# A change to a kernel

A Trainium2 kernel in raw Bass. Each change is traced through the code before it is run; then its result is given, and at the end why.

## The inputs

From the reference program:

~~~python
D_MODEL = 1024
BATCH = 1
SEQ = 512
DEPTH = 2
CHUNK = 64
Q_BLOCK = 128
RMS_EPS = 1e-6
ROPE_BASE = 10000.0
RET_HEADS = 8
RET_QK_DIM = D_MODEL // RET_HEADS
RET_V_DIM = 2 * RET_QK_DIM
RET_QK_WIDTH = RET_HEADS * RET_QK_DIM
RET_WIDTH = RET_HEADS * RET_V_DIM
RET_IN = 2 * RET_QK_WIDTH + 2 * RET_WIDTH
MLA_HEADS = 8
MLA_NOPE = 128
MLA_ROPE = 64
MLA_V = 128
MLA_WIDTH = MLA_HEADS * MLA_V
Q_LORA = 384
KV_LORA = 256
MLA_IN = Q_LORA + MLA_WIDTH
N_A_LAYERS = DEPTH // 2
N_B_LAYERS = DEPTH - N_A_LAYERS
CONV_WIDTH = 3
N_HEADS = 8
HEAD_DIM = D_MODEL // (2 * N_HEADS)
V_HEAD_DIM = 2 * HEAD_DIM
QK_WIDTH = N_HEADS * 2 * HEAD_DIM
V_WIDTH = N_HEADS * V_HEAD_DIM
D_FF = ((8 * D_MODEL // 3 + 127) // 128) * 128
PLE_DIM = 256
N_BUCKETS = 32
MAX_DISTANCE = 128
EPS = 1e-6
_drawn_inputs = setup_inputs
def setup_inputs(seed=0):
    out = dict(first_inputs(seed))
    for name, value in second_inputs(seed + 1).items():
        if name != "x":
            out[name + "_2"] = value
    return out
def setup_inputs(seed=0):
    import zlib
    import numpy as np
    out = dict(_drawn_inputs(seed))
    spreads = {}
    factors = {'g_q_lat': 3.591,
     'g_post_b': 3.555,
     'g_pre_ple_2': 19.901,
     'g_post_mix_2': 3.103,
     'g_post_ffn_2': 3.372,
     'g_post_ple_2': 3.399,
     'g_kv_2': 3.153,
     'g_subln_2': 4.283}
    for name, (base, spread) in spreads.items():
        noise = np.random.default_rng([zlib.crc32(name.encode()), seed]).standard_normal(out[name].shape)
        drawn = base * np.exp(spread * noise) if base else spread * noise
        out[name] = __import__('jax').numpy.asarray(drawn.astype(out[name].dtype))
    for name, factor in factors.items():
        out[name] = (out[name] * factor).astype(out[name].dtype)
    return out
~~~

## The kernel

This version passes the check below. Parts that the changes do not touch are left out, as marked.

~~~python
import math
import numpy as np
import concourse.bass as bass
from concourse import mybir
F32 = mybir.dt.float32
F32R = mybir.dt.float32r
I32 = mybir.dt.int32
ALU = mybir.AluOpType
ACT = mybir.ActivationFunctionType
AXX = mybir.AxisListType.X
P = 128
KD = 8
# ... lines 13 to 24 left out
D0 = 8192
# ... lines 26 to 35 left out
def rope_q(h):
    return tuple(192 * (h + i // 32 % 2) + 128 + 32 * (i // 64) + i % 32 for i in range(128))
def nope_q(h):
    return tuple(range(192 * h, 192 * h + 128))
# ... lines 40 to 110 left out
def weight_order():
    out = []
    def tile(name, c, K):
        out.extend((name, k, c) for k in range(K))
# ... lines 115 to 141 left out
    for h in range(1, 8):
        tile("w_in_a", h, KD)
        tile("w_in_a", h + 8, KD)
        pair("w_in_a", (16 + 2 * h, 17 + 2 * h), KD)
        tile("w_in_a", 32 + 2 * h, KD)
# ... lines 147 to 161 stand in the diff
            if h < 7:
                tile("w_uq", rope_q(h + 1), 3)
        if h < 7:
            tile("w_uk", h + 1, 2)
            tile("w_uq", nope_q(h + 1), 3)
# ... lines 167 to 199 left out
BLOCK = {b: i for i, b in enumerate(ORDER) if b is not None}
# ... lines 201 to 205 left out
class Counts:
    def __init__(self):
        self.value, self.n, self.handles = {}, {}, None
    def begin(self, handles):
        self.n, self.handles = {}, handles
    def tick(self, sem, *events, by=1):
        self.n[sem] = self.n.get(sem, 0) + by
        if self.handles is None:
            for e in events:
                self.value[e] = (sem, self.n[sem])
            return None, by
        return self.handles[sem], by
    def at(self, *event):
        if self.handles is None:
            return None, 1
        sem, n = self.value[event]
        return self.handles[sem], n
# ... lines 223 to 228 left out
class Slot:
    def __init__(self, ap):
        self.ap, self.tenant = ap, None
class Ring:
    def __init__(self, slots):
        self.slots, self.n = list(slots), 0
    def next(self):
        b = self.slots[self.n % len(self.slots)]
        self.n += 1
        return b
class Net:
# ... lines 240 to 242 left out
        self.tick, self.at = self.c.tick, self.c.at
        self.alloc()
        self.place, self.prior, self.smalls, self.smn, self.nheld = {}, {}, {}, 0, 0
        self.y_tenants = {}
        self.plan()
    def alloc(self):
# ... lines 249 to 254 left out
        self.FR = sb("FR", 8192 + 23040, F32R)
        self.MK = self.FR[:, D0 + 22528:D0 + 22784]
        self.X = sb("X", 4096, F32)
        self.R = sb("R", 512, F32)[:, :]
        self.R2 = sb("R2", 512, F32)[:, :]
# ... lines 260 to 268 left out
        self.acc = sb("acc", 512, F32)
        self.bank = [Slot(ctx.enter_context(nc.psum_tensor(f"pb{i}", [P, 512], F32))[:, :]) for i in range(8)]
        self.tmps = [Slot(self.T[:, 512 * i:512 * i + 512]) for i in range(6)]
        self.Y = [self.FD[:, 512 * m:512 * m + 512] for m in range(8)]
        self.y_slots = [Slot(y) for y in self.Y]
        fr, fd = self.fr, self.fd
        self.ret_qk = [fr(D0 + 512 * i, 512) for i in range(4)]
        self.ret_v = fr(D0 + 2048, 2048)
        self.ret_s = fr(D0 + 4096, 2560)
        self.ret_z = fr(D0 + 6656, 16384)
        self.ret_tab = fd(0, 1024)
        self.ret_dec = [fd(1024 + 512 * i, 512) for i in range(2)]
# ... lines 281 to 293 stand in the diff
        self.onehot, self.rb = self.FD[0:33, 4096:4736], self.FD[0:33, 4736:4744]
        self.ffn_at = {"ffn0": [D0 + 512 * i for i in range(2 * NF)],
                       "ffn1": [512 * i for i in range(16)] + [D0 + 512 * i for i in range(12)]
                       + [D0 + 14336 + 512 * i for i in range(16)]}
        self.kept = [fd(4096, 512), fd(4608, 512), self.R2]
        self.dif_qz = fr(0, 8192)
        self.dif_pt = fr(D0, 4096)
        self.dif_k = [fr(D0 + 4096 + 1024 * i, 1024) for i in range(2)]
        self.dif_v = [fr(XAT["dif"] + 2048 * i, 2048) for i in range(2)]
# ... lines 303 to 305 left out
    def fr(self, o, n):
        return self.FR[:, o:o + n]
# ... lines 308 to 311 left out
    def xin(self, at):
        if at == "steps":
            return lambda part, k: self.fr(D0 + 1024 * k + 512 * part, 512)
        return lambda part, k: self.fr(at + part * 4096 + 512 * k, 512)
# ... lines 316 to 319 left out
        if key not in self.smalls:
# ... lines 321 to 326 left out
        if key not in self.smalls:
# ... lines 328 to 330 left out
    def seat(self, slot, *key):
        self.place[key], self.prior[key] = slot.ap, slot.tenant
        slot.tenant = key
# ... lines 334 to 360 left out
        tmp = self.tmp
# ... lines 362 to 384 left out
    def plan_ret(self):
        self.tmp = Ring(self.tmps)
        tmp, seat, bank = self.tmp, self.seat, self.bank
        pr, sr = Ring(bank[0:3]), Ring(bank[3:5])
# ... lines 389 to 400 left out
        for h in range(8):
# ... lines 402 to 413 left out
            if h < 7:
                for p in range(2):
                    seat(pr.next(), "ret", "v", h + 1, p)
                for e in range(2):
                    seat(pr.next(), "ret", "g", h + 1, e)
                    seat(tmp.next(), "t", "ret", "g", h + 1, e)
        self.ring = Ring(bank[0:6])
        self.plan_out("ret", self.ring, lambda: turn(7))
    def plan_lat(self):
        tmp, seat, bank = self.tmp, self.seat, self.bank
        self.plan_entry("lat")
        seat(tmp.next(), "t", "lat", "mask")
        for m in range(2):
            seat(tmp.next(), "t", "lat", "kv", m)
# ... lines 428 to 431 left out
        for m in range(3):
            seat(tmp.next(), "t", "lat", "cq", m)
        pr = Ring([bank[6]] + [self.ring.next() for _ in range(6)] + [bank[7]])
        for m in range(8):
            seat(pr.next(), "lat", "g", m)
            if m == 1:
# ... lines 438 to 454 stand in the diff
                seat(tm.next(), "t", "lat", x, h)
        def head(what, h):
            seat(pr.next(), "lat", what, h)
            seat(tm.next(), "t", "lat", what, h)
        def value(h):
            for p in range(2):
                seat(pr.next(), "lat", "v", h, p)
        def scores(h, i):
            seat(srg.next(), "lat", "s", h, i)
            seat(probs.next(), "t", "lat", "s", h, i)
        def turn(h, i):
            seat(ptr.next(), "lat", "t", h, i)
# ... lines 467 to 476 stand in the diff
            if after and not even:
                rope(h + 1)
            elif after:
                head("k", h + 1)
            if h:
# ... lines 482 to 492 left out
            if h and even:
                value(h)
# ... lines 495 to 504 left out
        seat = self.seat
        self.ring = pr = Ring(self.bank[0:6])
        self.plan_entry("mix")
        own, self.tmp = self.tmp, Ring(self.tmps + self.y_slots)
# ... lines 509 to 518 left out
        self.tmp = own
        self.y_tenants["mix"] = [y.tenant for y in self.y_slots]
        self.plan_out("mix", pr)
    def plan_ffn(self, s, L):
        seat, pr = self.seat, self.ring
        self.plan_entry(s)
        own, self.tmp = self.tmp, Ring(self.tmps + self.y_slots)
        tmp = self.tmp
# ... lines 527 to 541 left out
        self.tmp = own
        self.y_tenants[s] = [y.tenant for y in self.y_slots]
        self.plan_out(s, pr)
    def plan_ple(self, s):
        seat, pr = self.seat, self.ring
# ... lines 547 to 572 left out
    def plan_dif(self):
        seat, bank = self.seat, self.late_banks + self.bank[6:8]
# ... lines 575 to 579 left out
        pr, srg, ptr = Ring(bank[0:2]), Ring(bank[2:5]), Ring(bank[5:7])
        self.extra = [Slot(self.fd(4096, 512)), Slot(self.fd(4608, 512)), Slot(self.R2), Slot(self.acc[:, :])]
        own, self.tmp = self.tmp, Ring(self.tmps + self.extra)
        tmp = self.tmp
        def key(h):
            seat(pr.next(), "dif", "k", h)
            seat(tmp.next(), "t", "dif", "k", h)
        def value(c, p):
            seat(pr.next(), "dif", "v", c, p)
# ... lines 589 to 608 left out
        for h in range(8):
# ... lines 610 to 614 left out
            if h == 7:
                seat(bank[1], "dif", "o", 0)
                pr = Ring(bank[0:1])
# ... lines 618 to 637 left out
        self.tmp = own
# ... lines 639 to 656 left out
    def hi_to(self, act, block):
        while self.n_hi <= min(block // UNIT + AHEAD, NUNITS - 1):
            u = self.n_hi
            src, hi, _ = self.unit(u)
            if u == 0:
                hi, src = hi[:, 512:1024], src[:, 512:1024]
            act.wait_ge(*self.at("load", u))
            if u >= RING:
                act.wait_ge(*self.at("unit", u - RING))
            act.activation(hi, src, ACT.Copy).then_inc(*self.tick("w_hi", ("w_hi", u)))
            self.n_hi += 1
    def lo_to(self, dve, block):
        while self.n_lo <= min(block // UNIT + AHEAD, NUNITS - 1):
            u = self.n_lo
            src, hi, lo = self.unit(u)
            if u == 0:
                src, hi, lo = [x[:, 512:1024] for x in (src, hi, lo)]
            dve.wait_ge(*self.at("w_hi", u))
            dve.tensor_tensor(lo, src, hi.bitcast(F32), ALU.subtract).then_inc(*self.tick("w_lo", ("w_lo", u)))
            self.n_lo += 1
# ... lines 677 to 691 left out
    def pe_tile(self, pe, key, name, c, K, xin, ready=None, between=None):
        for w in self.freed(*key):
            pe.wait_ge(*w)
        for k in range(K):
# ... lines 696 to 699 left out
            done = [("pe", *key)] if k == K - 1 else []
            m.then_inc(*self.tick("pe_proj", ("unit", u), *done))
            if between and k in between:
                between[k]()
    def pe_wide(self, pe, s, sets, keys, K, ready, between, first=0):
        for k in range(first, K):
            for n, (name, c, xin) in enumerate(sets):
# ... lines 707 to 714 left out
                done = [("pe", *keys[n])] if k == K - 1 else []
                m.then_inc(*self.tick("pe_proj", ("unit", u), *done))
            if k in between:
                between[k]()
    def pe_natural(self, pe, s, h, name, cs, K, xin, ready=None, halves=range(2), between=None):
        for p in halves:
            for w in self.freed(s, "v", h, p):
                pe.wait_ge(*w)
            for t in (2 * p, 2 * p + 1):
                sl = slice(128 * t, 128 * t + 128)
                out = self.place[s, "v", h, p][:, 256 * (t % 2):256 * (t % 2) + 256]
                for k in range(K):
# ... lines 727 to 731 left out
                    done = [("pe", s, "v", h, p)] if k == K - 1 and t % 2 else []
                    m.then_inc(*self.tick("pe_proj", ("unit", u), *done))
# ... lines 734 to 755 left out
    def pe_sums(self, pe, key, ready, more=(), p=None):
# ... lines 757 to 770 left out
    def pe_spread(self, pe, key, p=None):
# ... lines 772 to 778 left out
        m.then_inc(*self.tick("pe_spread", ("spread", *key)))
    def act_spread(self, act, key, to):
        act.wait_ge(*self.at("spread", *key))
        act.activation(to, self.place["spread", *key], ACT.Copy).then_inc(
            *self.tick("r_copy", ("r", *key), ("free", "spread", *key)))
    def dve_rms(self, dve, key, D, out_scale=1.0, p=None):
# ... lines 785 to 792 left out
    def dve_rsqrt(self, dve, key, a, y, done, out_scale=1.0):
# ... lines 794 to 819 left out
    def dve_scaled(self, dve, s, k, p):
        name, base, _, _ = POST[s]
        t, b = self.place["t", s, "z", k], BEFORE[s]
        key, first = (s, "post", p), 8 - SPLIT[b]
        if k == 0:
            dve.wait_ge(*self.at("spread", *key))
# ... lines 826 to 835 left out
        dve.scalar_tensor_tensor(out=part(t, p), in0=part(self.Y[k], p), scalar=self.col(name, base + k),
                                 in1=part(self.place["spread", *key], p), op0=ALU.mult, op1=ALU.mult).then_inc(
            *self.tick("scaled", ("scaled", s, k, p), *read))
    def dve_added(self, dve, s, k, p=None, made=None):
        q = () if p is None else (p,)
        dve.wait_ge(*self.at("scaled", s, k, *(q or made or ())))
        done = [("x", s, k), ("free", "t", s, "z", k)] if p != 0 else []
        dve.tensor_tensor(part(self.xt(k), p), part(self.xt(k), p), part(self.place["t", s, "z", k], p),
                          ALU.add).then_inc(*self.tick("added", ("x", s, k, *q), *done))
    def act_rounded(self, act, s, k, p=None):
        q = () if p is None else (p,)
        for g, (name, base, at) in enumerate(GAINS[s]):
# ... lines 848 to 852 left out
    def act_square(self, act, s, k):
        act.wait_ge(*self.at("x", s, k))
        if k == 0:
            act.activation(self.acc[:, :], self.xt(k), ACT.Square).then_inc(*self.tick("sq", ("acc", s, "x", 0)))
# ... lines 857 to 860 left out
    def dve_square(self, dve, s, k):
        dve.wait_ge(*self.at("sq", s, k))
        dve.wait_ge(*self.at("acc", s, "x", k - 1))
        dve.tensor_tensor(self.acc[:, :], self.acc[:, :], self.place["t", s, "sq", k], ALU.add).then_inc(
# ... lines 865 to 867 left out
        for g, (name, base, at) in enumerate(GAINS[s]):
# ... lines 869 to 994 left out
    def pe_out_end(self, pe, s, first, xin):
        name, K = OUT[s]
        after = [t for t in BEFORE if BEFORE[t] == s][0]
# ... lines 998 to 1000 left out
        for p in range(2):
            for m in halved:
# ... lines 1003 to 1005 left out
                for k in range(K):
# ... lines 1007 to 1009 left out
                    done = ([("pe", *key)] if k == K - 1 else []) + ([("pe", s, "o", 7)] if (p, m, k) == (1, 7, K - 1)
                                                                     else [])
                    i.then_inc(*self.tick("pe_proj", ("unit", u), *done))
# ... lines 1013 to 1016 left out
    def pe_out_steps(self, pe, s, steps, xin, ready):
        name, K = OUT[s]
        for k, m in steps:
# ... lines 1020 to 1026 left out
            done = [("pe", *key)] if k == K - 1 else []
            i.then_inc(*self.tick("pe_proj", ("unit", u), *done))
    def act_out(self, act, s, between, waits):
# ... lines 1030 to 1034 left out
        self.act_kept(act, s, waits)
    def act_kept(self, act, s, waits):
        name, K = OUT[s]
        for w in waits:
            act.wait_ge(*self.at(*w))
        for m in range(8):
            if m >= 4:
                self.hi_to(act, BLOCK[name, K - 1, m] if m < 7 else self.out_lead(s))
            self.act_keep(act, s, m, None if m < 8 - SPLIT[s] else 0)
        self.hi_to(act, BLOCK[name, K - 1, 7])
    def act_keep(self, act, s, m, p=None):
# ... lines 1046 to 1048 left out
        if m == 0:
            act.activation(self.acc[:, :], b, ACT.Square).then_inc(*self.tick("osq", ("acc", s, "y", 0)))
# ... lines 1051 to 1068 left out
    def pool_out(self, pool, s):
        for m in range(1, 7):
            halved = s in SPLIT and m >= 8 - SPLIT[s]
            for p in (range(1 if (s, m) == ("ple1", 6) else 2) if halved else (None,)):
                pool.wait_ge(*self.at("osq", s, m, *(() if p is None else (p,))))
                pool.wait_ge(*self.at("acc", s, "y", m - 1))
                done = [("acc", s, "y", m)] if p is None else []
                done += [("acc", s, "y", m, x) for x in range(2) if p in (None, x)]
                done += [("free", "t", s, "osq", m)] if p != 0 else []
                acc = part(self.acc[:, :], p)
                pool.tensor_tensor(acc, acc, part(self.place["t", s, "osq", m], p), ALU.add).then_inc(
                    *self.tick("acc", *done))
# ... lines 1081 to 1083 left out
    def dve_rope(self, dve, t, key, bank, tab, tabw):
        A, B = self.place["t", t, "A", *key], self.place["t", t, "B", *key]
# ... lines 1086 to 1091 left out
        C, Sn = tab[:, 0:512], tab[:, 512:1024]
        dve.tensor_tensor(A, b, C, ALU.mult)
        dve.tensor_tensor(B[64:128, :], b[0:64, :], Sn[0:64, :], ALU.mult)
        dve.tensor_tensor(B[0:64, :], b[64:128, :], Sn[64:128, :], ALU.mult).then_inc(
            *self.tick("rope_mul", ("rope_mul", t, *key), ("free", *bank)))
    def pool_rope(self, pool, t, key):
        A, B = self.place["t", t, "A", *key], self.place["t", t, "B", *key]
# ... lines 1099 to 1109 stand in the diff
        dve.wait_ge(*self.at(*r))
        if reuse:
            dve.wait_ge(*self.at(*reuse))
        dve.tensor_tensor(g, self.place[bank], self.R, ALU.mult).then_inc(
            *self.tick("gate_in", ("gate_in", s, *key), ("free", *bank)))
        if not later:
            self.dve_gate_out(dve, s, key, g)
    def dve_gate_out(self, dve, s, key, g):
        t = ("t", s, "tanh", *key) if s == "lat" else ("t", s, "g", *key)
        dve.wait_ge(*self.at("tanh", s, *key))
        dve.scalar_tensor_tensor(out=g, in0=self.place[t], scalar=1.0, in1=g, op0=ALU.add, op1=ALU.mult).then_inc(
            *self.tick("gate", ("gate", s, *key), ("free", *t)))
# ... lines 1122 to 1194 left out
    def act_ret(self, act):
        qk, S, Z = self.ret_qk, self.ret_s, self.ret_z
        def qk_out(h, n):
            act.wait_ge(*self.at("rope", "ret", h, n))
# ... lines 1199 to 1214 left out
        def turn(h):
            for e in range(2):
                k = 2 * h + e
                act.wait_ge(*self.at("gated", k))
# ... lines 1219 to 1267 left out
    def dve_ret(self, dve):
        S, Z = self.ret_s, self.ret_z
# ... lines 1270 to 1273 left out
        def gate(h, e, later=False):
# ... lines 1275 to 1316 left out
        def turn(h):
            for e in range(2):
                k, key = 2 * h + e, ("ret", "t", h, e)
                dve.wait_ge(*self.at("pe", *key))
                dve.wait_ge(*self.at("gate", "ret", h, e))
# ... lines 1322 to 1325 left out
                dve.scalar_tensor_tensor(out=self.place["t", "ret", "t", h, e], in0=self.place[key],
                                         scalar=self.gn[:, k:k + 1], in1=self.ret_gate_of(h, e), op0=ALU.mult,
                                         op1=ALU.mult).then_inc(*self.tick("gated", ("gated", k), ("free", *key)))
# ... lines 1329 to 1378 left out
        qk, S, Z = self.ret_qk, self.ret_s, self.ret_z
# ... lines 1380 to 1409 left out
    def sp_ret(self, sp):
        sp.dma_start(self.ret_tab, self.ins["rope_a"][:, :]).then_inc(*self.tick("tables_in", ("tab_in", "ret"), by=16))
# ... lines 1412 to 1440 left out
    def pe_lat(self, pe):
        xin_b, kin, qin = self.xin("steps"), self.lat_in(self.lat_ckv, 2), self.lat_in(self.lat_cq, 3)
        def rope(h):
            self.pe_tile(pe, ("lat", "r", h), "w_uq", rope_q(h), 3, qin, lambda k: ("cq", k))
        def key(h):
            self.pe_tile(pe, ("lat", "k", h), "w_uk", h, 2, kin, lambda k: ("ckv", k))
        def query(h):
            self.pe_tile(pe, ("lat", "q", h), "w_uq", nope_q(h), 3, qin, lambda k: ("cq", k))
        def value(h):
            self.pe_natural(pe, "lat", h, "w_uv", (h, h + 1), 2, kin, lambda k: ("ckv", k))
# ... lines 1451 to 1477 left out
        def values(h):
            v, pt, b = self.lat_v[h // 2 % 2], self.lat_pt, self.place["lat", "pv", h]
# ... lines 1480 to 1490 left out
        def out(group):
            self.pe_out_steps(pe, "lat", LAT_OUT[group], self.lat_zin, lambda k: ("lat_z", k))
        def gate(m):
            self.pe_tile(pe, ("lat", "g", m), "w_in_b", 3 + m, KD, xin_b)
        self.pe_entry(pe, "lat")
        for m in range(8):
# ... lines 1497 to 1511 stand in the diff
            scores(h, 0)
            if after and not even:
                rope(h + 1)
            elif after:
                key(h + 1)
# ... lines 1517 to 1523 left out
            elif not after:
                out("head 7, b")
            scores(h, 2)
            if after:
                query(h + 1)
# ... lines 1529 to 1549 left out
    def act_lat(self, act):
# ... lines 1551 to 1555 left out
        def rope(h):
            self.hi_to(act, BLOCK["w_uq", 2, rope_q(h)])
            q = self.lat_qr[h // 2 % 2]
            act.wait_ge(*self.at("rope", "lat", h))
            if h >= 4:
                act.wait_ge(*self.at("pe", "lat", "s", h - 3, 3))
            act.activation(q[:, 0:512], self.place["t", "lat", "A", h], ACT.Copy).then_inc(
                *self.tick("qr_hi", ("qr_hi", h // 2)))
        def head(what, h, buf):
            act.wait_ge(*self.at("head", what, h))
            if h >= 2:
                act.wait_ge(*self.at("pe", "lat", "s", h - 2, 3))
            act.activation(buf[h % 2][:, 0:512], self.place["t", "lat", what, h], ACT.Copy).then_inc(
                *self.tick("head_hi", ("head_hi", what, h)))
        def key(h):
            self.hi_to(act, BLOCK["w_uk", 1, h])
            head("k", h, self.lat_k)
        def query(h):
            head("q", h, self.lat_qn)
        def value(h):
            self.act_natural(act, "lat", h, self.lat_vdst(h), ("lat", "kv"), ("pe", "lat", "pv", h - 2) if h else None)
            self.hi_to(act, BLOCK["w_uv", 1, h + 1])
# ... lines 1578 to 1597 left out
        def values(h):
            act.wait_ge(*self.at("gated", "lat", h))
            if h == 0:
                act.wait_ge(*self.at("pe", "lat", "g", 7))
            act.activation(self.lat_z[:, 512 * h:512 * h + 512], self.place["t", "lat", "pv", h], ACT.Copy).then_inc(
# ... lines 1603 to 1611 left out
        for m in range(2):
            c = ("t", "lat", "kv", m)
            act.wait_ge(*self.at("latent", "kv", m))
            if m == 0:
                act.activation(self.acc[:, :], self.place[c], ACT.Square).then_inc(*self.tick("sq", ("acc", "kv", 0)))
# ... lines 1617 to 1621 left out
            scaled("g_kv_lat", m, self.place[c], self.lat_ckv[:, 512 * m:512 * m + 512], ("latent", "kv", m), "kv")
        self.hi_to(act, BLOCK["w_in_b", KD - 1, 3])
        for par in range(2):
            act.wait_ge(*self.at("rope", "lat", "kr"))
            act.activation(self.lat_kr[:, 1024 * par:1024 * par + 512], self.place["t", "lat", "A", "kr"], ACT.Copy,
                           scale=self.masks[:, par:par + 1]).then_inc(*self.tick("lat_hi", ("lat_hi", "kr", par)))
        self.hi_to(act, BLOCK["w_in_b", KD - 1, 4])
        for m in range(3):
            scaled("g_q_lat", m, self.place["t", "lat", "cq", m], self.lat_cq[:, 512 * m:512 * m + 512],
                   ("latent", "cq", m), "cq")
        for m in range(8):
            self.hi_to(act, BLOCK["w_in_b", KD - 1, 3 + m])
            if m == 1:
                act.wait_ge(*self.at("sums", "lat", "kv"))
                for i in range(3):
                    c = self.place["t", "lat", "cq", i]
                    act.wait_ge(*self.at("cq", i))
                    if i == 0:
                        act.activation(self.acc[:, :], c, ACT.Square).then_inc(
                            *self.tick("sq", ("acc", "cq", 0), ("free", "t", "lat", "cq", 0)))
                    else:
                        for w in self.freed("t", "lat", "cqsq", i):
# ... lines 1644 to 1659 stand in the diff
            scores(h, 0)
            if after and even:
                key(h + 1)
            if h:
                turn(h - 1, 3)
            if after and not even:
                rope(h + 1)
# ... lines 1667 to 1673 left out
            if after:
                query(h + 1)
            scores(h, 3)
            if after:
                self.hi_to(act, BLOCK["w_uq", 2, nope_q(h + 1)])
# ... lines 1679 to 1685 left out
            if h and even:
                value(h)
            turn(h, 2)
        out("turn")
        turn(7, 3)
        out("values")
# ... lines 1692 to 1698 stand in the diff
            dve.wait_ge(*self.at("lat_hi", what, m))
            dve.scalar_tensor_tensor(out=lo, in0=src, scalar=self.col(name, m), in1=hi.bitcast(F32), op0=ALU.mult,
                                     op1=ALU.subtract).then_inc(*self.tick("lat_lo", *done))
        def latent(what, m, bank):
            t = ("t", "lat", what, m)
# ... lines 1704 to 1707 left out
            dve.tensor_tensor(self.place[t], self.place[bank], self.R, ALU.mult).then_inc(
                *self.tick("latent", ("latent", what, m), ("free", *bank)))
        def rope(h):
            self.lo_to(dve, BLOCK["w_uq", 2, rope_q(h)])
            self.dve_rope(dve, "lat", (h,), ("lat", "r", h), tab, ("tables", "lat", 1))
        def head(what, h, R, r):
            t, b = ("t", "lat", what, h), ("lat", what, h)
            dve.wait_ge(*self.at("pe", *b))
            dve.wait_ge(*self.at(*r))
            for w in self.freed(*t):
                dve.wait_ge(*w)
            dve.tensor_tensor(self.place[t], self.place[b], R, ALU.mult).then_inc(
                *self.tick("head", ("head", what, h), ("free", *b)))
        def key(h):
# ... lines 1722 to 1728 stand in the diff
        def scores(h, i):
            mx, nm = self.small(("mx", h, i), 1), self.small(("nm", h, i), 1)
            self.small(("rs", "lat", h, i), 1)
            dve.wait_ge(*self.at("pe", "lat", "s", h, i))
            dve.tensor_reduce(mx, self.place["lat", "s", h, i][:, 0:128 * (i + 1)], AXX, ALU.max).then_inc(
# ... lines 1734 to 1745 left out
        def values(h):
            t, b = ("t", "lat", "pv", h), ("lat", "pv", h)
            dve.wait_ge(*self.at("pe", *b))
            dve.wait_ge(*self.at("gate", "lat", h))
# ... lines 1750 to 1762 left out
        self.lo_to(dve, BLOCK["w_in_b", KD - 1, 3])
        self.dve_tables(dve, tab, ("tab_in", "lat", 0), ("r", "lat", "pre"), ("tables", "lat", 0))
        self.dve_rope(dve, "lat", ("kr",), ("lat", "w", 2), tab, ("tables", "lat", 0))
        for par in range(2):
            o = 1024 * par
            hi, lo = self.lat_kr[:, o:o + 512], self.lat_kr[:, o + 512:o + 1024]
            done = [("kr", par)] + ([("free", "t", "lat", "A", "kr")] if par else [])
            dve.wait_ge(*self.at("lat_hi", "kr", par))
            dve.scalar_tensor_tensor(out=lo, in0=self.place["t", "lat", "A", "kr"], scalar=self.masks[:, par:par + 1],
                                     in1=hi.bitcast(F32), op0=ALU.mult, op1=ALU.subtract).then_inc(
                *self.tick("lat_lo", *done))
        self.lo_to(dve, BLOCK["w_in_b", KD - 1, 4])
        for m in range(3):
            latent("cq", m, ("lat", "w", 3 + m))
        for m in range(3):
            scaled("g_q_lat", m, self.place["t", "lat", "cq", m], self.lat_cq[:, 512 * m:512 * m + 512],
                   self.lat_cq[:, 1536 + 512 * m:2048 + 512 * m], "cq", ("cq", m))
        for m in range(8):
            self.lo_to(dve, BLOCK["w_in_b", KD - 1, 3 + m])
            self.dve_gate(dve, "lat", (m,), ("lat", "g", m), self.lat_gate[m], ("r", "lat", "pre"),
                          ("y_read", "lat") if m == 0 else None)
            if m == 1:
# ... lines 1785 to 1796 stand in the diff
            scores(h, 0)
            if after and even:
                key(h + 1)
            invert(h, 0)
            if after and not even:
                rope(h + 1)
# ... lines 1803 to 1810 left out
            if after:
                query(h + 1)
# ... lines 1813 to 1832 left out
    def pool_lat(self, pool):
        def rope(h):
            self.pool_rope(pool, "lat", (h,))
            q, A = self.lat_qr[h // 2 % 2], ("t", "lat", "A", h)
            pool.wait_ge(*self.at("qr_hi", h // 2))
            pool.tensor_tensor(q[:, 512:1024], self.place[A], q[:, 0:512].bitcast(F32), ALU.subtract).then_inc(
                *self.tick("qr_lo", ("qr", h // 2), ("free", *A)))
        def head(what, h, buf):
            o, t = buf[h % 2], ("t", "lat", what, h)
            pool.wait_ge(*self.at("head_hi", what, h))
            pool.tensor_tensor(o[:, 512:1024], self.place[t], o[:, 0:512].bitcast(F32), ALU.subtract).then_inc(
                *self.tick("head_lo", (what, h), ("free", *t)))
        def values(h):
            t = ("t", "lat", "pv", h)
            pool.wait_ge(*self.at("z_hi", "lat", h))
            pool.tensor_tensor(self.lat_z[:, 4096 + 512 * h:4608 + 512 * h], self.place[t],
                               self.lat_z[:, 512 * h:512 * h + 512].bitcast(F32), ALU.subtract).then_inc(
                *self.tick("z_lo", ("lat_z", h), ("free", *t)))
        def add(what, i, tmp):
            pool.wait_ge(*self.at("sq", what, i))
            pool.wait_ge(*self.at("acc", what, i - 1))
            pool.tensor_tensor(self.acc[:, :], self.acc[:, :], self.place[tmp], ALU.add).then_inc(
                *self.tick("acc", ("acc", what, i), ("free", *tmp)))
        add("kv", 1, ("t", "lat", "kvsq", 1))
# ... lines 1857 to 1865 stand in the diff
                rope(h + 1)
            if after:
                head("k", h + 1, self.lat_k)
                head("q", h + 1, self.lat_qn)
            if h:
                values(h - 1)
        values(7)
        self.pool_out(pool, "lat")
    def sp_lat(self, sp):
        def tables(n):
            sp.dma_start(self.lat_tab, self.ins["rope_b"][:, :]).then_inc(
                *self.tick("tables_in", ("tab_in", "lat", n), by=16))
        sp.wait_ge(*self.at("pe", "ret", "o", 7))
        tables(0)
# ... lines 1880 to 1885 left out
        tables(1)
# ... lines 1887 to 1893 left out
    def act_tap(self, act, u, o, w, after, done):
# ... lines 1895 to 1897 left out
        act.activation(self.place[o], self.place[u], ACT.Copy, scale=w).then_inc(*self.tick("tap", done))
    def dve_taps(self, dve, u, o, w, after, done):
        u, o = self.place[u], self.place[o]
        dve.wait_ge(*self.at(*after))
        dve.scalar_tensor_tensor(out=o[:, 1:512], in0=u[:, 0:511], scalar=w[1], in1=o[:, 1:512], op0=ALU.mult,
                                 op1=ALU.add).then_inc(*self.tick("taps", (*done[0], "one")))
        dve.wait_ge(*self.at(*done[0], "one"))
        dve.scalar_tensor_tensor(out=o[:, 2:512], in0=u[:, 0:510], scalar=w[0], in1=o[:, 2:512], op0=ALU.mult,
                                 op1=ALU.add).then_inc(*self.tick("taps", *done))
# ... lines 1907 to 1916 left out
        def tile(m, i):
            self.pe_tile(pe, ("mix", "p", m, i), "w_sc_in_2", (8 + m, 16 + m, m)[i], KD, xin)
# ... lines 1919 to 1951 left out
    def dve_mix(self, dve):
        def front(m):
# ... lines 1954 to 1960 left out
            dve.tensor_tensor(self.place[a], self.place[b[0]], self.R2, ALU.mult).then_inc(
# ... lines 1962 to 1965 left out
            dve.tensor_tensor(self.place[g], self.place[b[2]], self.R, ALU.mult).then_inc(
# ... lines 1967 to 1980 left out
        dve.tensor_tensor(self.R2, self.R, self.R, ALU.mult).then_inc(*self.tick("r_squared", ("r_squared",)))
# ... lines 1982 to 1999 left out
    def sp_mix(self, sp):
        scr = self.ins["scr"]
        sp.wait_ge(*self.at("gated", "lat", 7))
# ... lines 2003 to 2005 left out
        for m in range(8):
            if m >= 2:
                self.load_to(sp, BLOCK["w_sc_in_2", KD - 1, m])
            for n in self.mix_rows(m):
                for i in range(2):
                    sp.wait_ge(*self.at("bias_row", i))
                    done = (), (("bias_out", i), ("free", "t", "mix", "bias", i))
                    sp.dma_start(bass.AP(scr.tensor, 16 * n * (TW + 1) + 320 * i,
                                         [[P * (TW + 1), 8], [TW + 1, 16], [1, 320]]),
                                 self.place["t", "mix", "bias", i][0:8, 0:320].unsqueeze(1).broadcast_to([8, 16, 320])
                                 ).then_inc(*self.tick(f"bias_out{i}", *done[n == 7], by=16))
# ... lines 2017 to 2032 left out
    def act_ffn(self, act, s, L):
        down, at = OUT[s][0], self.p_at(f"ple{L}")[0]
# ... lines 2035 to 2057 left out
        for k in range(2):
            act.wait_ge(*self.at("p_in", L, k))
            act.wait_ge(*self.at("pe", s, "up", NF - 1, 1))
            act.activation(self.fr(at[0] + 512 * k, 512), self.place["t", s, "p", k], ACT.Copy).then_inc(
                *self.tick("p_hi", ("p_hi", L, k)))
        self.act_out(act, s, {}, [("free", *t) for t in self.y_tenants[s]])
    def dve_ffn(self, dve, s, L):
        down, at = OUT[s][0], self.p_at(f"ple{L}")[0]
        def front(m):
            for i in range(2):
# ... lines 2068 to 2072 left out
                dve.tensor_tensor(self.place[u], self.place[b], self.R, ALU.mult).then_inc(
# ... lines 2074 to 2098 left out
        for k in range(2):
            dve.wait_ge(*self.at("p_hi", L, k))
            dve.tensor_tensor(self.fr(at[1] + 512 * k, 512), self.place["t", s, "p", k],
                              self.fr(at[0] + 512 * k, 512).bitcast(F32), ALU.subtract).then_inc(
# ... lines 2103 to 2126 left out
    def pe_ple(self, pe, s, L):
        name, after = f"w_ple_proj_2_{L}", "dif" if L == 0 else "end"
# ... lines 2129 to 2147 left out
        def gate(m, p, between=None):
# ... lines 2149 to 2201 left out
    def ple_square(self, act, s, m, p=None):
        q = () if p is None else (p,)
        act.wait_ge(*self.at("y_kept", s, m, *q))
        if m == 0:
            act.activation(self.acc[:, :], self.Y[m], ACT.Square).then_inc(*self.tick("osq", ("acc", s, "y", 0)))
# ... lines 2207 to 2216 left out
    def ple_gate_in(self, dve, s, m, p=None):
# ... lines 2218 to 2226 left out
        dve.tensor_tensor(part(self.place[t], p), part(self.place[b], p), part(self.R, p), ALU.mult).then_inc(
            *self.tick("gate_in", ("gate_in", s, m, *q), ("free", *b)))
    def ple_product(self, dve, s, m, p=None):
# ... lines 2230 to 2232 left out
        if m < 3:
            b = self.kept[m]
            dve.wait_ge(*self.at("kept", s, m))
            done = [("kept_read", s, m)]
        else:
            b = self.place[s, "proj", m, *q]
            dve.wait_ge(*self.at("pe", s, "proj", m, *q))
            done = [("free", s, "proj", m, *q)]
# ... lines 2241 to 2291 left out
    def pe_dif(self, pe):
        QZ, pt, xin = self.dif_qz, self.dif_pt, self.xin(XAT["dif"])
        def key(h):
            self.pe_tile(pe, ("dif", "k", h), "w_kv_2", h, KD, self.dif_xkv, (lambda k: ("xkv", k)) if h == 0 else None,
                         h and {1: lambda: scores(h - 1, 1), 3: lambda: h >= 3 and finish(h - 3),
                                4: lambda: scores(h - 1, 2)})
        def value(c, halves, between=None):
            self.pe_natural(pe, "dif", c, "w_kv_2", (8 + 2 * c, 9 + 2 * c), KD, self.dif_xkv, None, halves, between)
# ... lines 2300 to 2356 left out
        def query(m):
            for k in range(KD):
                if k == 0:
                    for w in self.freed("dif", "q", m):
                        pe.wait_ge(*w)
                wh, wl, u = self.weights(pe, "w_q_2", k, m)
                i = self.mm(pe, self.place["dif", "q", m], [(wh, xin(0, k)), (wh, xin(1, k)), (wl, xin(0, k))], k == 0,
                            k == KD - 1)
                done = [("pe", "dif", "q", m)] if k == KD - 1 else []
                i.then_inc(*self.tick("pe_proj", ("unit", u), *done))
# ... lines 2367 to 2409 left out
    def act_dif(self, act):
# ... lines 2411 to 2414 left out
        def query(h):
            act.wait_ge(*self.at("q_in", h))
            act.activation(QZ[:, 1024 * h:1024 * h + 512], self.place["t", "dif", "q", h], ACT.Copy).then_inc(
                *self.tick("q_hi", ("q_hi", h)))
        def key(h):
            if h >= 3:
                rounded(h - 3)
            if h % 2 == 0:
                self.hi_to(act, BLOCK["w_kv_2", KD - 1, h])
                if h:
                    self.hi_to(act, BLOCK["w_kv_2", 3, 9 + h])
            act.wait_ge(*self.at("dif_kin", h))
            if h >= 2:
                act.wait_ge(*self.at("pe", "dif", "s", h - 2, 3, 1))
            act.activation(self.dif_k[h % 2][:, 0:512], self.place["t", "dif", "k", h], ACT.Copy).then_inc(
                *self.tick("k_hi", ("k_hi", h)))
        def value(c, halves):
            self.act_natural(act, "dif", c, self.dif_vdst(c), ("dif", "pre"),
                             ("pe", "dif", "pv", 2 * c - 3) if c >= 2 else None, halves)
# ... lines 2434 to 2516 left out
    def dve_dif(self, dve):
        TB, R = self.dif_tb, self.R
# ... lines 2519 to 2523 left out
        def query(h):
            t, b = ("t", "dif", "q", h), ("dif", "w", h) if h < 6 else ("dif", "q", h)
            dve.wait_ge(*self.at("pe", *b))
            dve.wait_ge(*self.at("r", "dif", "pre"))
            for w in self.freed(*t):
                dve.wait_ge(*w)
            dve.tensor_tensor(self.place[t], self.place[b], R, ALU.mult).then_inc(
                *self.tick("q_in", ("q_in", h), ("free", *b)))
        def key(h):
            if h % 2 == 0:
                self.lo_to(dve, BLOCK["w_kv_2", KD - 1, h])
            t, b = ("t", "dif", "k", h), ("dif", "k", h)
            dve.wait_ge(*self.at("pe", *b))
            for w in self.freed(*t):
                dve.wait_ge(*w)
            dve.tensor_tensor(self.place[t], self.place[b], R, ALU.mult).then_inc(
                *self.tick("dif_kin", ("dif_kin", h), ("free", *b)))
        def value(c, halves):
            self.dve_natural(dve, "dif", c, self.dif_vdst(c), ("dif", "pre"), halves)
# ... lines 2543 to 2558 left out
        def combine(h, a):
# ... lines 2560 to 2569 left out
            for i in (a, a + 1):
                t0, t1 = [self.dif_s(h, i, p) for p in range(2)]
                done = [("free", *self.dif_row(h, i, 1))] if i >= 2 else []
                dve.scalar_tensor_tensor(out=t0, in0=t1, scalar=w[:, i:i + 1], in1=t0, op0=ALU.mult,
                                         op1=ALU.add).then_inc(*self.tick("probs", ("probs", "dif", h, i), *done))
# ... lines 2575 to 2682 left out
        def key(h):
            t, o = ("t", "dif", "k", h), self.dif_k[h % 2]
            pool.wait_ge(*self.at("k_hi", h))
            pool.tensor_tensor(o[:, 512:1024], self.place[t], o[:, 0:512].bitcast(F32), ALU.subtract).then_inc(
                *self.tick("k_lo", ("dif_k", h), ("free", *t)))
# ... lines 2688 to 2922 left out
    for n, at in COLS.items():
# ... lines 2924 to 2939 left out
    shapes.update(ws=(NUNITS * 128, 128 * UNIT), cols=(128, NCOL), xT=(1024, 512), pT=(512, 512), rb=(33, 8),
                  lam=(1, 256))
# ... lines 2942 to 2950 left out
~~~

## The check

Each version is built for the chip and then run in the instruction-level simulator with its race detector on. The run must end, and the outputs must be finite and agree with the reference within bounds. A version can fail by a data race, a semaphore race, a deadlock, NaN or inf, wrong values, a read of memory that it has not written, or a refusal by the build. The simulator fills memory that was never written with NaN and refuses most reads of bytes that still belong to an earlier tile.

## Change 1, to the kernel above

~~~diff
--- before.py
+++ after.py
@@ -147,15 +147,17 @@
         tile("w_in_a", 33 + 2 * h, KD)
     out_proj("ret")
     wide(WIDE["lat"])
-    for m in range(8):
+    for m in range(6):
+        tile("w_in_b", 3 + m, KD)
+    tile("w_uq", rope_q(0), 3)
+    tile("w_uq", nope_q(0), 3)
+    tile("w_uk", 0, 2)
+    for m in (6, 7):
         tile("w_in_b", 3 + m, KD)
     def value_pair(h):
         if len(out) % 2:
             out.append(None)
         pair("w_uv", (h, h + 1), 2)
-    tile("w_uq", rope_q(0), 3)
-    tile("w_uq", nope_q(0), 3)
-    tile("w_uk", 0, 2)
     value_pair(0)
     for h in range(8):
         if h % 2:
@@ -281,13 +283,13 @@
         self.ret_gate = [fd(2048 + 512 * i, 512) for i in range(4)]
         self.ret_on = fd(4096, 1024)
         self.gn = self.keep[:, 8:24]
-        self.lat_k = [fr(D0 + 1024 * i, 1024) for i in range(2)]
-        self.lat_v = [fr(D0 + 2048 + 2048 * i, 2048) for i in range(2)]
-        self.lat_qn = [fr(D0 + 6144 + 1024 * i, 1024) for i in range(2)]
+        self.lat_k = [fr(1024 * i, 1024) for i in range(2)]
+        self.lat_v = [fr(2048 + 2048 * i, 2048) for i in range(2)]
+        self.lat_qn = [fr(6144 + 1024 * i, 1024) for i in range(2)]
         self.lat_ckv, self.lat_cq, self.lat_kr = fr(D0 + 8192, 2048), fr(D0 + 10240, 3072), fr(D0 + 13312, 2048)
         self.lat_qr = [fr(D0 + 15360 + 1024 * i, 1024) for i in range(2)]
         self.lat_pt = fr(D0 + 17408, 4096)
-        self.lat_z = fr(0, 8192)
+        self.lat_z = fr(D0, 8192)
         self.lat_gate = [fd(512 * i, 512) for i in range(8)]
         self.lat_tab = fd(4096, 1024)
         self.mix_e = fr(D0, 8192)
@@ -438,17 +440,21 @@
                 seat(pr.next(), "sums", "lat", "kv")
                 for i in (1, 2):
                     seat(tmp.next(), "t", "lat", "cqsq", i)
-            elif m == 3:
+            elif m == 4:
                 seat(pr.next(), "spread", "lat", "kv")
-            elif m == 4:
                 seat(pr.next(), "sums", "lat", "cq")
-            elif m == 6:
-                seat(bank[6], "spread", "lat", "cq")
             seat(tmp.next(), "t", "lat", "tanh", m)
+            if m == 5:
+                for x in "rqk":
+                    seat(pr.next(), "lat", x, 0)
+                seat(pr.next(), "spread", "lat", "cq")
+                for x in "kABq":
+                    seat(tmp.next(), "t", "lat", x, 0)
+        for p in range(2):
+            seat(pr.next(), "lat", "v", 0, p)
         pr, srg, ptr = Ring(bank[0:2]), Ring(bank[2:5]), Ring(bank[5:7])
         probs = Ring(self.tmps[0:4])
-        self.squares = Slot(self.acc[:, :])
-        tm = Ring(self.tmps[4:6] + [self.squares])
+        tm = Ring(self.tmps[4:6] + [Slot(self.R)])
         def rope(h):
             seat(pr.next(), "lat", "r", h)
             for x in "AB":
@@ -467,10 +473,6 @@
         def values(h):
             seat(bank[7], "lat", "pv", h)
             seat(tm.next(), "t", "lat", "pv", h)
-        rope(0)
-        head("q", 0)
-        head("k", 0)
-        value(0)
         for h in range(8):
             after, even = h < 7, h % 2 == 0
             scores(h, 0)
@@ -1099,11 +1101,12 @@
         pool.wait_ge(*self.at("rope_mul", t, *key))
         pool.tensor_tensor(A, A, B, ALU.add).then_inc(
             *self.tick("rope", ("rope", t, *key), ("free", "t", t, "B", *key)))
-    def dve_tables(self, dve, tab, loaded, r, done):
+    def dve_tables(self, dve, tab, loaded, r, done, R=None):
+        R = self.R if R is None else R
         for w in (loaded, r):
             dve.wait_ge(*self.at(*w))
-        dve.tensor_tensor(tab[:, 0:512], tab[:, 0:512], self.R, ALU.mult)
-        dve.tensor_tensor(tab[:, 512:1024], tab[:, 512:1024], self.R, ALU.mult).then_inc(
+        dve.tensor_tensor(tab[:, 0:512], tab[:, 0:512], R, ALU.mult)
+        dve.tensor_tensor(tab[:, 512:1024], tab[:, 512:1024], R, ALU.mult).then_inc(
             *self.tick("tables_scaled", done))
     def dve_gate(self, dve, s, key, bank, g, r, reuse=None, later=False):
         dve.wait_ge(*self.at("pe", *bank))
@@ -1497,15 +1500,14 @@
             gate(m)
             if m == 1:
                 self.pe_sums(pe, ("lat", "kv"), ("acc", "kv", 1))
-            elif m == 3:
+            elif m == 4:
                 self.pe_spread(pe, ("lat", "kv"))
-            elif m == 4:
                 self.pe_sums(pe, ("lat", "cq"), ("acc", "cq", 2))
-            elif m == 6:
+            elif m == 5:
+                rope(0)
+                query(0)
+                key(0)
                 self.pe_spread(pe, ("lat", "cq"))
-        rope(0)
-        query(0)
-        key(0)
         value(0)
         for h in range(8):
             after, even = h < 7, h % 2 == 0
@@ -1644,16 +1646,14 @@
                             act.wait_ge(*w)
                         act.activation(self.place["t", "lat", "cqsq", i], c, ACT.Square).then_inc(
                             *self.tick("sq", ("sq", "cq", i), ("free", "t", "lat", "cq", i)))
-            elif m == 3:
+            elif m == 4:
                 self.act_spread(act, ("lat", "kv"), self.R2)
             self.act_gate(act, "lat", (m,), self.lat_gate[m])
-        act.wait_ge(*self.at("gate", "lat", 7))
-        self.act_spread(act, ("lat", "cq"), self.R)
-        act.wait_ge(*self.at("pe", "lat", "g", 7))
-        rope(0)
-        query(0)
-        self.hi_to(act, BLOCK["w_uq", 2, nope_q(0)])
-        key(0)
+            if m == 5:
+                self.act_spread(act, ("lat", "cq"), self.acc[:, :])
+                head("k", 0, self.lat_k)
+                rope(0)
+                query(0)
         value(0)
         for h in range(8):
             after, even = h < 7, h % 2 == 0
@@ -1692,7 +1692,7 @@
         values(7)
         out("gated")
         out("last")
-        self.act_kept(act, "lat", [("gated", "lat", 7), ("free", *self.squares.tenant)])
+        self.act_kept(act, "lat", [("gated", "lat", 7), ("head", "q", 7)])
     def dve_lat(self, dve):
         tab = self.lat_tab
         def scaled(name, m, src, hi, lo, what, *done):
@@ -1722,7 +1722,7 @@
             self.lo_to(dve, BLOCK["w_uk", 1, h])
             head("k", h, self.R2, ("r", "lat", "kv"))
         def query(h):
-            head("q", h, self.R, ("r", "lat", "cq"))
+            head("q", h, self.acc[:, :], ("r", "lat", "cq"))
         def value(h):
             self.dve_natural(dve, "lat", h, self.lat_vdst(h), ("lat", "kv"))
             self.lo_to(dve, BLOCK["w_uv", 1, h + 1])
@@ -1785,12 +1785,11 @@
                 self.dve_rms(dve, ("lat", "kv"), 256)
             elif m == 4:
                 self.dve_rms(dve, ("lat", "cq"), 384)
-        self.dve_tables(dve, tab, ("tab_in", "lat", 1), ("r", "lat", "cq"), ("tables", "lat", 1))
-        dve.wait_ge(*self.at("y", "lat", "cq"))
-        rope(0)
-        query(0)
-        self.lo_to(dve, BLOCK["w_uq", 2, nope_q(0)])
-        key(0)
+            elif m == 5:
+                head("k", 0, self.R2, ("r", "lat", "kv"))
+                self.dve_tables(dve, tab, ("tab_in", "lat", 1), ("r", "lat", "cq"), ("tables", "lat", 1), self.acc[:, :])
+                rope(0)
+                query(0)
         value(0)
         for h in range(8):
             after, even = h < 7, h % 2 == 0
@@ -1857,9 +1856,9 @@
         self.pool_rope(pool, "lat", ("kr",))
         for i in (1, 2):
             add("cq", i, ("t", "lat", "cqsq", i))
+        head("k", 0, self.lat_k)
         rope(0)
         head("q", 0, self.lat_qn)
-        head("k", 0, self.lat_k)
         for h in range(8):
             after, even = h < 7, h % 2 == 0
             if after and not even:
~~~

### Trace

1. Hunks in order.
- `weight_order`: gates 0 to 5, then `w_uq` rope 0, nope 0 and `w_uk` 0, then gates 6 and 7.
- `alloc`: `lat_k`, `lat_v`, `lat_qn` go to FR 0..8192; `lat_z` goes to D0..D0+8192.
- `plan_lat`: new bank and tmp seats for head 0; `tm` takes R as third slot instead of acc; the four head-0 plan calls go.
- `dve_tables`: optional `R`.
- `pe_lat`: kv spread at m=4, head 0 and cq spread at m=5.
- `act_lat`: kv copy at m=4; cq copy to acc and head 0 at m=5; waits on `gate 7` and `g 7` go.
- `act_kept`: waits on `("head", "q", 7)`.
- `dve_lat`: q uses acc; head 0 at m=5; wait on `y lat cq` goes.
- `pool_lat`: k before rope and q.

2. Does PE consume weights in the listed order? PE runs gates 0..5, `rope(0)`, `query(0)`, `key(0)`, spread, gates 6, 7, `value(0)`. The list has 3+3+2 blocks between gates 5 and 6. The orders agree. The total count before `value_pair(0)` is unchanged, so its parity padding is too.

3. Can PE starve for head-0 weights at m=5? DVE calls `head("k", 0, ...)` with no `lo_to` for `w_uk`, and ACT waits for the cq spread, which PE issues after `key(0)`. Both have run their conversion for the last gate-5 block b, reaching unit `b // UNIT + AHEAD`. Head 0 needs b+1..b+8. UNIT is on a left-out line, but unit 0 is cut as `[:, 512:1024]`, which points to 1024 columns, or 8 blocks. Then (b+8)//8 = b//8+1, so an AHEAD of at least 1 covers `key(0)` exactly. AHEAD's value is not printed; its name and use imply at least 1. The conversion calls that name gate 6 come after head 0 on ACT and DVE, and head 0 needs nothing from PE beyond the cq spread, so at most this delays gate 6.

4. Does removing `lo_to` and `hi_to` for nope 0 starve `value(0)`? It needs four `w_uv` blocks, possibly after one pad, beyond gate 7. The m=7 calls reach eight blocks past gate 7 on the same reckoning, which covers them.

5. PSUM seats, ring of eight (slot 0 is bank 6, slot 7 is bank 7): g0:0, g1:1, sums kv:2, g2:3, g3:4, g4:5, spread kv:6, sums cq:7, g5:0, r:1, q:2, k:3, spread cq:4, g6:5, g7:6, v0:7 and 0. Priors of the second round are g0, g1, sums kv, g2, g3, g4, spread kv, sums cq, g5. PE issues in this same order. The gate banks are released by `gate_in`, `("free", *bank)`; the spread by `act_spread`. Release of the sums sits in left-out `dve_rms` lines, called at m=1 and m=4, before the reuse. No prior is released by something later than its successor.

6. The six-slot tmp ring, counted from cq0 as 0: cq 0..2, tanh0:3, cqsq1:4, cqsq2:5, tanh1:0, tanh2:1, tanh3:2, tanh4:3, tanh5:4, k:5, A:0, B:1, q:2, tanh6:3, tanh7:4. So k waits for Pool's add of cqsq 2, A, B and q for gates 1, 2, 3, and tanh6 for gate 4. All are earlier work, and `head` has `for w in self.freed(*t)`. The freed waits inside `dve_rope` and `act_gate` are left out.

7. Is there a cycle at m=4? ACT copies kv before `act_gate(4)`; the copy needs PE's spread, which needs DVE's rms at m=1. DVE's `gate(4)` waits for tanh 4, then runs rms cq. PE's sums cq needs `("acc", "cq", 2)`, from Pool after ACT's m=1 squares. It is acyclic.

8. At m=5, DVE runs gate 5, k, tables, rope, q. ACT runs gate 5, cq copy, k, rope, q. Pool runs k, rope, q. DVE's `head k` needs R2 and `pe k`; tables need the ACT copy, which needs only PE and rms cq. ACT's `head k` follows DVE's; ACT `rope` waits for Pool `rope`, and Pool's `head k` before it waits for `head_hi`, already issued by ACT. The order is the same on all three, so no wait points backwards. `tab_in 1` comes from `sp_lat`, whose loads around `tables(1)` are left out; whether one of them waits on gate 6 cannot be read there.

9. Is acc safe as the cq factor? ACT's write follows the PE spread, hence rms cq, the PE sums that read acc, and Pool's adds. Its printed readers are DVE tables 1 and `head("q", h, self.acc[:, :], ...)` for h 0..7. The next write is the Square in `act_keep`, behind `("head", "q", 7)`, the last read in DVE order. That closes it, and also shows why the old tenant wait is no longer needed.

10. Is R safe as a tmp slot with tenant None? Its first tenant gets no freed wait. The tenants are k, q, pv, A and B, all written first by DVE. The printed readers of the pre factor are DVE too: tables 0, `latent`, and `gate_in` up to m=7. The last of these is followed on DVE by a wait for tanh 7, which ACT computes from the gate input, so that read has finished. `Slot(self.R)` holds an access pattern, because R is stored as `[:, :]`. The R write of the mix stage depends on the lat output projection, so on every consumed head temporary.

11. FR 0..8192 gets k at 0..2048, v at 2048..6144, q at 6144..8192, with no overlap. Gates 6 and 7 still read x at D0..D0+8192 through `xin("steps")`, so the early k and q writes now miss it; this takes the place of the removed `g 7` wait. The ret buffers start at D0, leaving low FR to earlier input. Any earlier PE reader precedes `pe k 0`, and the Trainium skill's TensorE page says matmuls start and complete in program order.

12. `lat_z` now lands on the x input. ACT `values(0)` contains `act.wait_ge(*self.at("pe", "lat", "g", 7))`, which orders the first write after the last x reader. Later heads follow on ACT, and Pool's low halves follow `z_hi`. `lat_ckv` starts at D0+8192, clear of it. At the far end `mix_e` reuses D0, but its inputs come from mix projections that PE runs after the lat output matmuls. The offset of the mix input is left out; since `mix_e` fills D0..D0+8192 beside it, an overlap with `lat_z` is unlikely.

13. Does the dropped `y lat cq` wait matter? DVE tables wait on `("r", "lat", "cq")`, which passes through the PE spread that needs y. It is implied.

14. Weighing: no printed line gives a fault. The riskiest new access is `lat_z` over the gates' input, closed by the `g 7` wait in `values`; next is acc, closed by `head q 7`. The leftover doubt is a deadlock through the unprinted AHEAD and the loads around `tables(1)`. The forecast is that it passes.

Verdict before the run: it passes the check (chance of passing: 82 in 100).

### Result

The version passed the check.

## Why change 1 passed

A near version failed with a data race:

~~~text
RaceCondition: Single-core race (core 0)
WRITE(FR) without proper synchronization with prior op READ(FR) which is PE instruction #2781, but this WRITE is only synchronized with PE instructions through #2778.
Prior Instruction I-12593 :  PE Matmult out=[dt.float32@pb1_set:[[512, 128], [1, 512]]] in=[dt.float32r@FR_set+8192:[[31232, 128], [1, 512]], dt.float32r@WL_set+1024:[[4096, 128], [1, 128]]] start_tensor_calc=False stop_tensor_calc=False tile_size=(128, 128) tile_position=(0, 0)  update:S[s_pe_proj]++1
[cut]
~~~

From that version to this one:

~~~diff
--- before.py
+++ after.py
@@ -284,11 +284,11 @@
         self.ret_on = fd(4096, 1024)
         self.gn = self.keep[:, 8:24]
-        self.lat_k = [fr(D0 + 1024 * i, 1024) for i in range(2)]
-        self.lat_v = [fr(D0 + 2048 + 2048 * i, 2048) for i in range(2)]
-        self.lat_qn = [fr(D0 + 6144 + 1024 * i, 1024) for i in range(2)]
+        self.lat_k = [fr(1024 * i, 1024) for i in range(2)]
+        self.lat_v = [fr(2048 + 2048 * i, 2048) for i in range(2)]
+        self.lat_qn = [fr(6144 + 1024 * i, 1024) for i in range(2)]
         self.lat_ckv, self.lat_cq, self.lat_kr = fr(D0 + 8192, 2048), fr(D0 + 10240, 3072), fr(D0 + 13312, 2048)
         self.lat_qr = [fr(D0 + 15360 + 1024 * i, 1024) for i in range(2)]
         self.lat_pt = fr(D0 + 17408, 4096)
-        self.lat_z = fr(0, 8192)
+        self.lat_z = fr(D0, 8192)
         self.lat_gate = [fd(512 * i, 512) for i in range(8)]
         self.lat_tab = fd(4096, 1024)
@@ -1655,5 +1655,4 @@
                 rope(0)
                 query(0)
-        act.wait_ge(*self.at("pe", "lat", "g", 7))
         value(0)
         for h in range(8):
~~~

The easiest break is ACT writing head 0's key and query while PE still has gates 6 and 7 to run. Those gates read x through `xin("steps")`, at `D0 + 1024 * k + 512 * part`, which is D0 to D0+8192. The diff removes the ACT wait on `("pe", "lat", "g", 7)` that stood before head 0.

The line that keeps this right is `self.lat_k = [fr(1024 * i, 1024) for i in range(2)]`, with `lat_v` and `lat_qn` beside it: these buffers now fill columns 0 to 8192.

The near version kept them at D0 and put the wait before `value(0)`, after `head("k", 0, ...)` and `query(0)`. Its message names a PE read of `FR_set+8192`, 512 columns, against `WL_set`: x part 0, step 0. `lat_k[0][:, 0:512]` there was columns 8192 to 8704, so the unnamed write is likely ACT's key copy. ACT had waited for the cq spread, likely #2778; #2781 is then likely the third matmul of gate 6.

In the unchanged kernel the `g 7` wait before head 0 protected the same bytes. `lat_z` now takes D0, and `values(0)` still waits for `("pe", "lat", "g", 7)`. The rule, that a write must be ordered after an earlier read, comes from the message; the addresses come from the code.

On a chip. No chip run of this version is shown, and a pass in the simulator leaves that open.

The trace in hindsight. The forecast was right. Step 11 decided it: the early k and q writes "now miss it", which "takes the place of the removed `g 7` wait". Step 12 then closed the moved `lat_z`. Step 3 rested on unprinted `UNIT` and `AHEAD`, step 8 on the left-out loads around `tables(1)`, step 10 on the left-out `act_gate`, and step 12 on the unprinted offset of the mix input. The result settles these for the simulator: no deadlock arose and no race was reported there.

To carry over. When a block is issued earlier than the last reads of a shared input region, compare its output columns with that input's columns, and check that any buffer swapped into the region still waits for the last reader.
